# A change to a kernel

A Trainium2 kernel in raw Bass. Each change is traced through the code before it is run; then its result is given, and at the end why.

## The inputs

From the reference program:

~~~python
D_MODEL = 1024
BATCH = 1
SEQ = 1024
DEPTH = 1
BRANCH_WIDTH = D_MODEL // 2
N_BRANCHES = 4
CHUNK = 64
CONV_WIDTH = 4
NORM_EPS = 1e-6
HGRN_HEADS = 4
HGRN_EXPAND = BRANCH_WIDTH // HGRN_HEADS
HGRN_FDIM = HGRN_HEADS * HGRN_EXPAND
HGRN_VDIM = BRANCH_WIDTH
HGRN_VHEAD = HGRN_VDIM // HGRN_HEADS
SSD_DINNER = BRANCH_WIDTH
SSD_HEADDIM = 64
SSD_HEADS = SSD_DINNER // SSD_HEADDIM
SSD_GROUPS = 2
SSD_HPG = SSD_HEADS // SSD_GROUPS
SSD_STATE = 64
SSD_CONV_DIM = SSD_DINNER + 2 * SSD_GROUPS * SSD_STATE
GLA_HEADS = 4
GLA_KDIM = BRANCH_WIDTH // 2
GLA_VDIM = BRANCH_WIDTH
GLA_HEAD_K = GLA_KDIM // GLA_HEADS
GLA_HEAD_V = GLA_VDIM // GLA_HEADS
GLA_GATE_RANK = 16
GLA_GATE_NORMALIZER = 16.0
LRU_WIDTH = BRANCH_WIDTH
LRU_BLOCKS = 8
LRU_BLOCK = LRU_WIDTH // LRU_BLOCKS
LRU_C = 8.0
D_FF = ((8 * D_MODEL // 3 + 255) // 256) * 256
D_IN = sum(IN_SPLITS)
F32 = jnp.float32
_first_inputs = first_inputs
_narrow_inputs = first_inputs
DEPTH_2 = 2
D_HEAD = 64
GRID_W = 64
def setup_inputs(seed=0):
    out = dict(first_inputs(seed))
    for name, value in second_inputs(seed + 1).items():
        if name != "x":
            out[name + "_2"] = value
    return out
def setup_inputs(seed=0):
    import zlib
    import numpy as np
    out = dict(_drawn_inputs(seed))
    spreads = {}
    factors = {'gla_gate_b': 3.336,
     'lru_ba': 8.0,
     'lru_bx': 5.877,
     'norm_e_2': 3.571,
     'gq_a_2': 8.0,
     'gk_a_2': 8.0,
     'rpb_a_2': 4.7,
     'gq_b_2': 8.0,
     'gk_b_2': 8.0,
     'g_cq_2': 8.0,
     'g_ckv_2': 7.996,
     'gq_c_2': 8.0,
     'gk_c_2': 8.0,
     'gq_d_2': 21.64,
     'lam_q1_2': 16.159,
     'lam_k1_2': 34.712,
     'lam_k2_2': 42.564,
     'gk_d_2': 8.0,
     'g_sub_d_2': 8.0}
    for name, (base, spread) in spreads.items():
        noise = np.random.default_rng([zlib.crc32(name.encode()), seed]).standard_normal(out[name].shape)
        drawn = base * np.exp(spread * noise) if base else spread * noise
        out[name] = __import__('jax').numpy.asarray(drawn.astype(out[name].dtype))
    for name, factor in factors.items():
        out[name] = (out[name] * factor).astype(out[name].dtype)
    return out
~~~

## The kernel

This version passes the check below. Parts that the changes do not touch are left out, as marked.

~~~python
from contextlib import ExitStack
import math
import numpy as np
import concourse.bass as bass
from concourse import mybir
F32 = mybir.dt.float32
I32 = mybir.dt.int32
ALU = mybir.AluOpType
ACT = mybir.ActivationFunctionType
AX = mybir.AxisListType
P = 128
D = 1024
# ... lines 13 to 16 left out
HQ, HF, HI, HG = 0, 512, 1024, 1536
SZ, SX, SDT = 2048, 2560, 3328
GQ, GK, GV, GG, GLR = 3336, 3592, 3848, 4360, 4872
LX, LG, MG = 4888, 5400, 5912
DFF = 2816
NF = DFF // P
# ... lines 23 to 28 stand in the diff
for _name, _n in [("nmix", 8), ("nffn", 8), ("nf", 8), ("ne", 8), ("no", 8), ("hnw", 1), ("gnw", 1),
                  ("scw", 24), ("scb", 6), ("lcw", 16), ("lcb", 4), ("ba", 4), ("bx", 4), ("lam", 4),
                  ("gb", 2), ("sd", 4), ("snw", 4), ("dtb", 1), ("alog", 1), ("gqa", 1), ("gka", 1),
# ... lines 32 to 39 left out
CEPS = CNB + 64
CONE = CEPS + 1
NCST = CONE + 1
def build(nc, a):
    with ExitStack() as ctx:
# ... lines 45 to 48 left out
        AR = sb("AR", [P, 29, L])
        WR = sb("WR", [P, 4, 8, P])
        CST = sb("CST", [P, NCST])
        MSK = sb("MSK", [P, NLEV + 1, P], I32)
        PAR = sb("PAR", [P, NPAR])
        SM = sb("SM", [P, 40])
        PS = [ctx.enter_context(nc.psum_tensor(f"ps{i}", [P, L], F32)) for i in range(4)]
# ... lines 56 to 58 left out
        s_dve_step = sem("dve_step")
        s_act_step = sem("act_step")
# ... lines 61 to 87 left out
        s_osq = sem("osq")
# ... lines 89 to 95 left out
        s_hn_done = sem("hn_done")
        s_rope_tmp = sem("rope_tmp")
# ... lines 98 to 100 left out
        s_negmax = sem("negmax")
        s_pexp = sem("pexp")
        s_probs = sem("probs")
        s_qbd = sem("qbd")
# ... lines 105 to 108 left out
        s_kraw = sem("kraw")
        s_od_done = sem("od_done")
        s_lamv = sem("lamv")
        filled = [ctx.enter_context(nc.semaphore(f"filled{i}")) for i in range(4)]
        freed = [ctx.enter_context(nc.semaphore(f"freed{i}")) for i in range(4)]
        w_in = [ctx.enter_context(nc.semaphore(f"w_in{i}")) for i in range(4)]
        def A(i):
            return AR[:, i, :]
# ... lines 117 to 119 left out
        def cm(name, p=P, q=P):
            return CST[0:p, CM[name]:CM[name] + q]
        IDENT = cm("ident")
        QBD = AR[:, 4:6, :].rearrange("p a (r c) -> p (a r) c", c=P)
        MSKF = MSK[:, :, :].rearrange("p a b -> p (a b)").bitcast(F32)
        epsc = CST[:, CEPS:CEPS + 1]
# ... lines 126 to 131 left out
        def bank(name):
            return J[name] % 4
        def turn(name):
            return J[name] // 4 + 1
        block = ctx.enter_context(nc.Block())
        def weave(main, side):
            main, side = iter(main), iter(side)
            for _ in main:
# ... lines 140 to 151 stand in the diff
                n = njobs[0]
# ... lines 153 to 162 left out
            def gemm(name, src, rhs=None, m=P, kp=P, nk=8, dup=False, o0=0, ps=None):
                rhs = rhs or (lambda k: XN[:, k, :])
                if ps is None:
                    pt, n = opn(name)
                    pe.wait_ge(freed[n % 4], n // 4)
                else:
                    pt, n = ps
                wt = weight(src, n, m, kp, nk, dup)
                for h in range(2):
                    for k in range(nk):
                        mm = pe.matmul(pt[o0:o0 + m, h * 512:h * 512 + 512], wt[0:kp, k, 0:m],
                                       rhs(k)[0:kp, h * 512:h * 512 + 512], start=k == 0, stop=k == nk - 1)
                if ps is None:
                    mm.then_inc(filled[n % 4], 1)
# ... lines 177 to 182 left out
            def reduce_job(name, mat, srcs, m=P):
                pt, n = opn(name)
                pe.wait_ge(freed[n % 4], n // 4)
                for h in range(2):
                    for i, s in enumerate(srcs):
                        mm = pe.matmul(pt[0:m, h * 512:h * 512 + 512], mat, s[0:m, h * 512:h * 512 + 512],
                                       start=i == 0, stop=i == len(srcs) - 1)
                mm.then_inc(filled[n % 4], 1)
# ... lines 191 to 434 left out
            cnt = {"hn": 0, "s": 0, "unit": 0}
            def hn(name, mat, m=P):
                pe.wait_ge(freed[bank(name)], turn(name))
                reduce_job(("hn", cnt["hn"]), mat, [A(22)], m)
# ... lines 439 to 450 stand in the diff
                gemm(("ga", p), cols(wie, EG + p * P))
                yield
            def prep_bkv():
# ... lines 454 to 458 left out
                pe.wait_ge(freed[bank(("vb",))], turn(("vb",)))
                transposes(("vbt",), A(27))
# ... lines 461 to 471 stand in the diff
                gemm(("cq", 1), cols(wio, OCQ + P))
# ... lines 473 to 478 left out
                gemm(("kpe",), cols(wio, OKPE, 32), m=32, o0=64)
                pe.wait_ge(s_hn_done, cnt["hn"])
# ... lines 481 to 491 stand in the diff
                yield
                rope(cnt["hn"] - 1, cm("pC", 96, 96), A(10 + h % 2), 96)
                yield
                if h % 2 == 0:
# ... lines 496 to 532 stand in the diff
                            if kind == "A":
# ... lines 534 to 538 left out
                            else:
                                for h in range(2):
                                    mm = pe.matmul(pt[:, h * 512:h * 512 + 512],
# ... lines 542 to 549 stand in the diff
                        pr = A(16 + (b % 2) * nm)
# ... lines 551 to 559 stand in the diff
                        pT = A(20 + b % 2)
                        if kind == "A":
# ... lines 562 to 570 left out
                        else:
                            oo = o0(un)
                            for c in range(NT):
                                mm = pe.matmul(pt[oo:oo + dv, 0:P], v(un, c), pT[:, c * P:c * P + P],
                                               start=c == 0, stop=c == NT - 1)
# ... lines 576 to 626 stand in the diff
            pe.wait_ge(s_normed, 5 * KD)
# ... lines 628 to 630 left out
            mm = pe.matmul(pt[:, 0:2], cm("one", 64), SM[0:64, 30:32], start=True, stop=True)
# ... lines 632 to 644 stand in the diff
# ... lines 645 to 653 left out
        def _(sp):
# ... lines 655 to 660 left out
            def load(w, src, m, kp, nk, dup):
                dst = WR[:, w % 4]
                if len(src.shape) == 2:
                    dst = dst[0:kp, 0, 0:m]
                elif src.shape[1] == 2 and src.shape[2] == 64:
                    dst = dst[:, 0, :].rearrange("p (h c) -> p h c", h=2)
                elif dup:
                    dst = dst.rearrange("p k (two c) -> p k two c", two=2)[:, 0:nk, 0, :]
                    sp.dma_start(dst, src).then_inc(w_dup, 16)
                    dst = WR[:, w % 4].rearrange("p k (two c) -> p k two c", two=2)[:, 0:nk, 1, :]
                    sp.wait_ge(w_dup, 16 * (dups[0] + 1))
                    dups[0] += 1
                else:
                    dst = dst[:, 0:nk, 0:m]
# ... lines 675 to 714 left out
        def _(act):
            done = {}
            def tick(sem):
                done[sem.name] = done.get(sem.name, 0) + 1
                return done[sem.name]
# ... lines 720 to 936 left out
            def ffn(i):
                for j in range(2):
                    ng, nu = n1 + 2 * j, n1 + 2 * j + 1
# ... lines 940 to 953 left out
            cnt = {"hn": 0, "unit": 0, "s": 0, "vs": 0}
            def raw(name, dst, sq, m=P):
# ... lines 956 to 960 left out
                act.wait_ge(s_act_step, tick(s_act_step))
# ... lines 962 to 964 left out
            def root(m=P):
                i = cnt["hn"]
                act.wait_ge(filled[bank(("hn", i))], turn(("hn", i)))
                act.activation(A(23)[0:m, :], PS[bank(("hn", i))][0:m, :], ACT.Sqrt, bias=epsc[0:m])\
# ... lines 969 to 998 stand in the diff
                act.wait_ge(freed[bank(("ga", p))], turn(("ga", p)))
                yield
# ... lines 1001 to 1006 stand in the diff
                for j in range(2):
# ... lines 1008 to 1026 stand in the diff
                act.wait_ge(s_hn_done, cnt["hn"])
                for j in range(2):
                    act.wait_ge(filled[bank(("cq", j))], turn(("cq", j)))
                    t = PS[bank(("cq", j))]
                    act.activation(A(18 + j), t[:, :], ACT.Copy).then_inc(s_act_step, 1)
                    act.wait_ge(s_act_step, tick(s_act_step))
# ... lines 1033 to 1035 left out
                root()
# ... lines 1037 to 1107 stand in the diff
                            c = (b % 2) * 2 + m
                            if kind != "A" and b >= base + 2:
                                act.wait_ge(filled[bank(("T", b - 2))], turn(("T", b - 2)))
                            elif kind != "A" and base >= 2:
                                act.wait_ge(filled[bank(("T", b - 2))], turn(("T", b - 2)))
                            pr = A(16 + (b % 2) * nm + m)
                            cnt["s"] += 1
                            act.wait_ge(s_negmax, cnt["s"])
                            if kind == "A":
                                for rr in range(2):
                                    act.activation(pr[:, rr * 512:rr * 512 + 512], pr[:, rr * 512:rr * 512 + 512], ACT.Exp,
                                         bias=SM[:, 20 + 2 * (b % 2) + rr:21 + 2 * (b % 2) + rr],
                                         accum_out=SM[:, 24 + 2 * (b % 2) + rr:25 + 2 * (b % 2) + rr]).then_inc((s_pexp if rr else s_act_step), 1)
                                    act.wait_ge((s_pexp if rr else s_act_step), tick((s_pexp if rr else s_act_step)))
                            else:
                                act.activation(pr, PS[J[("S", b, m)] % 4][:, :], ACT.Exp, scale=scale,
# ... lines 1124 to 1131 stand in the diff
                        act.activation(A(20 + b % 2), PS[bank(("T", b))][:, :], ACT.Copy)\
                            .then_inc(freed[bank(("T", b))], 1)
# ... lines 1134 to 1161 stand in the diff
            norm(4)
            act.wait_ge(s_normed, 5 * KD)
            act.wait_ge(filled[bank(("lam",))], turn(("lam",)))
            act.activation(SM[:, 32:34], PS[bank(("lam",))][:, 0:2], ACT.Exp)\
                .then_inc(freed[bank(("lam",))], 1)
# ... lines 1167 to 1179 stand in the diff
                    .then_inc(freed[bank(("out", t))], 1)
# ... lines 1181 to 1184 left out
        def _(v):
            done = {}
            def tick(sem):
                done[sem.name] = done.get(sem.name, 0) + 1
                return done[sem.name]
            def TT(o, x, y, op):
                return v.tensor_tensor(o, x, y, op)
# ... lines 1192 to 1195 left out
            def STT(o, x, s, y, op0, op1):
                return v.scalar_tensor_tensor(out=o, in0=x, scalar=s, in1=y, op0=op0, op1=op1)
# ... lines 1198 to 1502 left out
            def rope(x, m=P):
# ... lines 1504 to 1510 left out
                TT(x[0:m, :], x[0:m, :], A(25)[0:m, :], ALU.mult).then_inc(s_dve_step, 1)
                v.wait_ge(s_dve_step, tick(s_dve_step))
                TT(x[0:m, :], x[0:m, :], A(27)[0:m, :], ALU.add).then_inc(s_rope_tmp, 1)
                v.wait_ge(s_rope_tmp, tick(s_rope_tmp))
            def prep_a(p):
                v.wait_ge(s_bias_in, 16 * (p + 1))
                b = A(25 + p % 2)[:, 0:960].rearrange("p (r c) -> p r c", c=64)
# ... lines 1518 to 1523 stand in the diff
                yield
                yield
                yield
            def prep_bkv():
                v.wait_ge(s_tab_in, 32)
                for j in range(2):
                    hn(A(10 + j), par("gkb"))
                    rope(A(10 + j))
# ... lines 1532 to 1541 stand in the diff
                cnt["hn"] += 1
                v.reciprocal(A(23), A(23)).then_inc(s_dve_step, 1)
                v.wait_ge(s_dve_step, tick(s_dve_step))
                STT(A(18), A(18), par("gcq", 0), A(23), ALU.mult, ALU.mult).then_inc(s_dve_step, 1)
                v.wait_ge(s_dve_step, tick(s_dve_step))
                STT(A(19), A(19), par("gcq", 1), A(23), ALU.mult, ALU.mult).then_inc(s_hn_done, 1)
                v.wait_ge(s_hn_done, tick(s_hn_done))
                hn(A(28), par("gckv"))
# ... lines 1550 to 1555 stand in the diff
                yield
                hn(A(10 + h % 2), par("gkc"), 96)
                yield
                rope(A(10 + h % 2), 96)
# ... lines 1560 to 1566 stand in the diff
                yield
                rope(A(8 + h % 2))
                yield
                hn(A(10 + h % 2), par("gkd"))
                yield
                rope(A(10 + h % 2))
                pad_keys(A(10 + h % 2), (A(24), MSKF)[h % 2])
# ... lines 1574 to 1585 stand in the diff
                            v.wait_ge(filled[bank(("S", b, m))], turn(("S", b, m)))
                            t = PS[bank(("S", b, m))]
                            if kind == "A":
# ... lines 1589 to 1604 left out
                                TS(SM[:, 20 + c0:22 + c0], mx, -1.0).then_inc(s_negmax, 1)
                                v.wait_ge(s_negmax, tick(s_negmax))
                            else:
                                v.tensor_reduce(mx[:, 0:1], t[:, :], AX.X, ALU.max).then_inc(s_dve_step, 1)
# ... lines 1609 to 1617 stand in the diff
                        q = slice((u % 8) * P, (u % 8) * P + P)
                        if kind == "D":
                            v.tensor_copy(od[:, q], t[:, 0:P])\
# ... lines 1621 to 1628 stand in the diff
                                    v.tensor_tensor(od[e, q].rearrange("p (r c) -> p r c", r=2),
                                                    t[e, 0:256].rearrange("p (r c) -> p r c", r=2)[:, :, hh * 64:hh * 64 + 64],
                                                    g[e, q].rearrange("p (r c) -> p r c", r=2), ALU.mult)\
                                        .then_inc(s_od_done if hh else s_dve_step, 1)
                                    v.wait_ge(s_od_done if hh else s_dve_step, tick(s_od_done if hh else s_dve_step))
                            else:
                                v.tensor_tensor(od[oo:oo + nv, q], t[oo:oo + nv, 0:P], g[oo:oo + nv, q], ALU.mult)\
                                    .then_inc(s_od_done, 1)
# ... lines 1637 to 1640 left out
                    if s < nu:
# ... lines 1642 to 1659 left out
                        elif kind == "D":
# ... lines 1661 to 1664 left out
                            STT(pr, A(17 + (b % 2) * nm), rc[:, 1:2], pr, ALU.mult, ALU.add).then_inc(s_probs, 1)
                            v.wait_ge(s_probs, tick(s_probs))
                        else:
                            TS(pr, pr, rc[:, 0:1]).then_inc(s_probs, 1)
# ... lines 1669 to 1710 stand in the diff
            TT(SM[:, 29:30], SM[:, 33:34], SM[:, 32:33], ALU.subtract).then_inc(s_dve_step, 1)
            v.wait_ge(s_dve_step, tick(s_dve_step))
            TS(SM[:, 29:30], SM[:, 29:30], -LAM_INIT, None, ALU.add).then_inc(s_dve_step, 1)
            v.wait_ge(s_dve_step, tick(s_dve_step))
            TS(SM[:, 28:29], par("gsub"), 1.0 - LAM_INIT).then_inc(s_dve_step, 1)
# ... lines 1716 to 1728 stand in the diff
# ... lines 1729 to 1850 left out
~~~

## The check

Each version is built for the chip and then run in the instruction-level simulator with its race detector on. The run must end, and the outputs must be finite and agree with the reference within bounds. A version can fail by a data race, a semaphore race, a deadlock, NaN or inf, wrong values, a read of memory that it has not written, or a refusal by the build. The simulator fills memory that was never written with NaN and refuses most reads of bytes that still belong to an earlier tile. The race detector takes semaphore waits and drains, with what follows from them, as order. Queue order serves between TensorE's matmuls and transposes, except in the row-tile case below; on another engine it does not order a compute instruction's write after an earlier compute instruction's read, whatever the distance. It also counts as data races, when nothing orders them, two engines on one PSUM bank and 32-partition quadrant, reads included; two matmuls from different row tiles of one tiling mode into one bank and quadrant; and two Pool instructions in which different Q7 cores both read or both write the same 16 partitions, the cores being counted from each operand's start partition. A wait on an engine's compute instruction covers its earlier compute instructions. Most reads of SBUF or PSUM bytes last written under another tensor's name are refused, padding included.

## Change 1, to the kernel above

~~~diff
--- before.py
+++ after.py
@@ -23,6 +23,8 @@
 EQA, EKA, EVA, EQB, EKB, EVB, EG = 0, 512, 1024, 1536, 2048, 2176, 2304
 OCQ, OCKV, OKPE, OQD, OKD, OVD, OG = 0, 256, 384, 416, 928, 1440, 1952
 LAM_INIT = 0.8 - 0.6 * math.exp(-0.3)
+LAG = 2
+POST = 5
 NLEV = 7
 PC = {}
 _at = 0
@@ -140,12 +142,20 @@
                 next(side, None)
             for _ in side:
                 pass
+        def chain(steps, *preps):
+            for prep in preps:
+                n = 0
+                for _ in prep:
+                    n += 1
+                    yield
+                assert n <= steps
+                for _ in range(steps - n):
+                    yield
         win, wbr, wout, wfi, wfo = a["w_in"][0], a["w_branch"][0], a["w_out"][0], a["w_ffn_in"][0], a["w_ffn_out"][0]
         wie, woe, wio, woo = a["w_in_e_2"][0], a["w_out_e_2"][0], a["w_in_o_2"][0], a["w_out_o_2"][0]
         wcq, wckv = a["w_cq_b_2"][0], a["w_ckv_b_2"][0]
         def cols(w, c0, m=P, k0=0, nk=8):
             return w[k0 * P:(k0 + nk) * P, c0:c0 + m].rearrange("(k p) c -> p k c", p=P)
-        UNITS_A = [("A", p, u) for p in range(4) for u in range(8)]
         @block.tensor
         def _(pe):
             def opn(name):
@@ -439,12 +449,13 @@
                 cnt["hn"] += 1
             def prep_a(p):
                 gemm(("qa", p), cols(wie, EQA + p * P))
+                yield
                 hn(("qa", p), cm("blk64"))
-                yield
                 gemm(("ka", p), cols(wie, EKA + p * P))
+                yield
                 hn(("ka", p), cm("blk64"))
-                yield
                 gemm(("va", p), cols(wie, EVA + p * P))
+                yield
                 pe.wait_ge(freed[bank(("va", p))], turn(("va", p)))
                 transposes(("vat", p), A(27))
                 yield
@@ -461,11 +472,11 @@
                 yield
             def prep_b(p):
                 gemm(("qb", p), cols(wie, EQB + p * P))
+                yield
                 hn(("qb", p), cm("blk64"))
+                gemm(("gb", p), cols(wie, EG + 512 + p * P))
                 yield
                 rope(cnt["hn"] - 1, cm("pB"), A(8 + p % 2))
-                yield
-                gemm(("gb", p), cols(wie, EG + 512 + p * P))
                 yield
             def prep_c0():
                 gemm(("cq", 0), cols(wio, OCQ))
@@ -481,11 +492,14 @@
                 yield
             def prep_c(h):
                 gemm(("qc", h), cols(wcq, h * 96, 96, nk=2), rhs=lambda k: A(18 + k), m=96, nk=2)
+                yield
                 hn(("qc", h), cm("o96", 96, 96), 96)
+                if h % 2 == 0:
+                    gemm(("gc", h // 2), cols(wio, OG + h // 2 * P))
                 yield
                 rope(cnt["hn"] - 1, cm("pC", 96, 96), A(8 + h % 2), 96)
-                yield
                 gemm(("kc", h), cols(wckv, h * 128, 64, nk=1), rhs=lambda k: A(28), m=64, nk=1)
+                yield
                 pe.wait_ge(s_kraw, h + 1)
                 reduce_job(("hn", cnt["hn"]), cm("o96", 96, 96), [A(22)], 96)
                 cnt["hn"] += 1
@@ -496,37 +510,40 @@
                     p = h // 2
                     src = wckv.rearrange("k (h c) -> k h c", c=128)[:, 2 * p:2 * p + 2, 64:128]
                     gemm(("vc", p), src, rhs=lambda k: A(28), nk=1)
+                yield
+                if h % 2 == 0:
                     pe.wait_ge(freed[bank(("vc", p))], turn(("vc", p)))
                     transposes(("vct", p), A(27))
                 yield
-                if h % 2 == 0:
-                    gemm(("gc", h // 2), cols(wio, OG + h // 2 * P))
                 yield
             def prep_d(h):
                 gemm(("qd", h), cols(wio, OQD + h * P))
+                yield
                 hn(("qd", h), cm("blk64"))
+                gemm(("kd", h), cols(wio, OKD + h * P))
                 yield
                 rope(cnt["hn"] - 1, cm("pD"), A(8 + h % 2))
                 yield
-                gemm(("kd", h), cols(wio, OKD + h * P))
                 hn(("kd", h), cm("blk64"))
                 yield
                 rope(cnt["hn"] - 1, cm("pD"), A(10 + h % 2))
-                yield
                 gemm(("vd", h), cols(wio, OVD + h * P))
+                yield
                 pe.wait_ge(freed[bank(("vd", h))], turn(("vd", h)))
                 transposes(("vdt", h), A(27))
                 yield
                 gemm(("gd", h), cols(wio, OG + 512 + h * P))
                 yield
+                yield
             def attend(kind, units, q, k, v, dk, ready, o0, dv):
                 nu = len(units)
-                ready()
                 base = cnt["unit"]
                 nm = 2 if kind == "D" else 1
-                for s in range(nu + 2):
+                for s in range(nu + LAG + 1 + (3 if kind == "D" else 0)):
                     if s < nu:
                         un = units[s]
+                        if un[2] == 0:
+                            ready(un[1])
                         for m in range(nm):
                             pt, n = opn(("S", base + s, m))
                             pe.wait_ge(freed[n % 4], n // 4)
@@ -542,8 +559,8 @@
                                                    q(un)[0:dk, un[2] * P:un[2] * P + P],
                                                    k(un, m)[0:dk, h * 512:h * 512 + 512], start=True, stop=True)
                             mm.then_inc(filled[n % 4], 1)
-                    if 1 <= s <= nu:
-                        b = base + s - 1
+                    if LAG <= s < nu + LAG:
+                        b = base + s - LAG
                         pe.wait_ge(s_probs, b + 1)
                         pt, n = opn(("T", b))
                         pe.wait_ge(freed[n % 4], n // 4)
@@ -551,9 +568,9 @@
                         for c in range(NT):
                             mm = pe.transpose(pt[:, c * P:c * P + P], pr[:, c * P:c * P + P], IDENT)
                         mm.then_inc(filled[n % 4], 1)
-                    if s >= 2:
-                        b = base + s - 2
-                        un = units[s - 2]
+                    if LAG + 1 <= s < nu + LAG + 1:
+                        b = base + s - LAG - 1
+                        un = units[s - LAG - 1]
                         pe.wait_ge(freed[bank(("T", b))], turn(("T", b)))
                         pt, n = opn(("O", b))
                         pe.wait_ge(freed[n % 4], n // 4)
@@ -576,51 +593,48 @@
                         mm.then_inc(filled[n % 4], 1)
                     yield
                 cnt["unit"] += nu
-            def att_a(p):
-                def ready():
+            def att_a():
+                def ready(p):
                     pe.wait_ge(s_qbd, p + 1)
                     pe.wait_ge(s_vs_in, 32 * (p + 1))
-                return attend("A", [("A", p, u) for u in range(8)], lambda un: A(8 + un[1] % 2),
-                              lambda un: A(10 + un[1] % 2), None, 64, ready, None, 64)
-            def att_b(p):
-                def ready():
-                    pe.wait_ge(s_rope_tmp, 2 + p + 1)
+                return attend("A", [("A", p, u) for p in range(4) for u in range(8)], None,
+                              lambda un: A(10 + un[1] % 2), None, None, ready, None, P)
+            def att_b():
+                def ready(h):
+                    pe.wait_ge(s_rope_tmp, 2 + h // 2 + 1)
                     pe.wait_ge(s_kz, 2)
-                    pe.wait_ge(freed[bank(("vbt",))], turn(("vbt",)))
-                units = [("B", 2 * p + j, u) for j in range(2) for u in range(8)]
-                return attend("B", units, lambda un: A(8 + p % 2), lambda un, m: A([10, 18][un[1] % 2] + un[1] // 4),
+                return attend("B", [("B", h, u) for h in range(8) for u in range(8)],
+                              lambda un: A(8 + un[1] // 2 % 2), lambda un, m: A([10, 18][un[1] % 2] + un[1] // 4),
                               lambda un, c: A(12)[:, c * P + un[1] // 4 * 64:c * P + un[1] // 4 * 64 + 64],
                               P, ready, lambda un: (un[1] % 2) * 64, 64)
-            def att_c(h):
-                def ready():
+            def att_c():
+                def ready(h):
                     pe.wait_ge(s_rope_tmp, 6 + 2 * h + 2)
                     pe.wait_ge(freed[bank(("vct", h // 2))], turn(("vct", h // 2)))
-                units = [("C", h, u) for u in range(8)]
-                return attend("C", units, lambda un: A(8 + h % 2), lambda un, m: A(10 + h % 2),
-                              lambda un, c: A(12 + h // 2 % 2)[:, c * P + h % 2 * 64:c * P + h % 2 * 64 + 64],
-                              96, ready, lambda un: (h % 2) * 64, 64)
-            def att_d(h):
-                def ready():
+                return attend("C", [("C", h, u) for h in range(8) for u in range(8)],
+                              lambda un: A(8 + un[1] % 2), lambda un, m: A(10 + un[1] % 2),
+                              lambda un, c: A(12 + un[1] // 2 % 2)[:, c * P + un[1] % 2 * 64:c * P + un[1] % 2 * 64 + 64],
+                              96, ready, lambda un: (un[1] % 2) * 64, 64)
+            def att_d():
+                def ready(h):
                     pe.wait_ge(s_kz, 2 + h + 1)
                     pe.wait_ge(freed[bank(("vdt", h))], turn(("vdt", h)))
-                units = [("D", h, u) for u in range(8)]
-                yield from attend("D", units, lambda un: A(8 + h % 2),
-                                  lambda un, m: (A(10 + h % 2), (A(24), MSKF)[h % 2])[m],
-                                  lambda un, c: A(12 + h % 2)[:, c * P:c * P + P], P, ready, lambda un: 0, 128)
-                pe.wait_ge(s_osq, h + 1)
-                reduce_job(("odn", h), cm("o128"), [A(22)])
-                yield
+                steps = attend("D", [("D", h, u) for h in range(4) for u in range(8)], lambda un: A(8 + un[1] % 2),
+                               lambda un, m: (A(10 + un[1] % 2), (A(24), MSKF)[un[1] % 2])[m],
+                               lambda un, c: A(12 + un[1] % 2)[:, c * P:c * P + P], P, ready, lambda un: 0, 128)
+                for s, _ in enumerate(steps):
+                    yield
+                    if s >= 8 and s % 8 == POST:
+                        h = s // 8 - 1
+                        pe.wait_ge(s_osq, h + 1)
+                        reduce_job(("odn", h), cm("o128"), [A(22)])
             norm(3)
             pe.wait_ge(s_normed, 4 * KD)
             weave(prep_a(0), ())
-            for p in range(3):
-                weave(att_a(p), prep_a(p + 1))
-            weave(att_a(3), ())
+            weave(att_a(), chain(8, prep_a(1), prep_a(2), prep_a(3)))
             weave(prep_bkv(), ())
             weave(prep_b(0), ())
-            for p in range(3):
-                weave(att_b(p), prep_b(p + 1))
-            weave(att_b(3), ())
+            weave(att_b(), chain(16, prep_b(1), prep_b(2), prep_b(3)))
             pe.wait_ge(s_od_done, 32 + 64)
             proj("wout_e", woe, lambda k: A(k), [(0, 8)])
             norm(4)
@@ -632,13 +646,9 @@
             mm.then_inc(filled[n % 4], 1)
             weave(prep_c0(), ())
             weave(prep_c(0), ())
-            for h in range(7):
-                weave(att_c(h), prep_c(h + 1))
-            weave(att_c(7), ())
+            weave(att_c(), chain(8, *[prep_c(h) for h in range(1, 8)]))
             weave(prep_d(0), ())
-            for h in range(3):
-                weave(att_d(h), prep_d(h + 1))
-            weave(att_d(3), ())
+            weave(att_d(), chain(8, *[prep_d(h) for h in range(1, 4)]))
             pe.wait_ge(s_od_done, 32 + 64 + 64 + 4)
             proj("wout_o", woo, lambda k: A(k), [(0, 8)])
             for k in range(4):
@@ -969,30 +979,33 @@
                     .then_inc(freed[bank(("hn", i))], 1)
                 act.wait_ge(freed[bank(("hn", i))], turn(("hn", i)))
                 cnt["hn"] += 1
-            def to_tokens(name, tname, dst):
+            def to_sbuf(name):
                 act.wait_ge(filled[bank(name)], turn(name))
-                act.activation(A(27), PS[bank(name)][:, :], ACT.Copy)\
-                    .then_inc(freed[bank(name)], 1)
+                act.activation(A(27), PS[bank(name)][:, :], ACT.Copy).then_inc(freed[bank(name)], 1)
                 act.wait_ge(freed[bank(name)], turn(name))
-                act.wait_ge(filled[bank(tname)], turn(tname))
-                act.activation(dst, PS[bank(tname)][:, :], ACT.Copy)\
-                    .then_inc(freed[bank(tname)], 1)
-                act.wait_ge(freed[bank(tname)], turn(tname))
+            def to_tokens(name, dst):
+                act.wait_ge(filled[bank(name)], turn(name))
+                act.activation(dst, PS[bank(name)][:, :], ACT.Copy).then_inc(freed[bank(name)], 1)
+                act.wait_ge(freed[bank(name)], turn(name))
             def prep_a(p):
                 if p >= 2:
-                    act.wait_ge(s_od_done, 8 * (p - 1))
+                    act.wait_ge(s_negmax, 8 * (p - 1))
                 act.dma_start(A(25 + p % 2)[:, 0:960], a["rpb"][p]).then_inc(s_bias_in, 16)
                 raw(("qa", p), A(8 + p % 2), A(22))
+                yield
                 root()
-                yield
                 raw(("ka", p), A(10 + p % 2), A(22))
+                yield
                 root()
-                yield
-                to_tokens(("va", p), ("vat", p), A(12 + p % 2))
+                to_sbuf(("va", p))
+                yield
+                to_tokens(("vat", p), A(12 + p % 2))
                 v, vs = tt(A(12 + p % 2)), tt(A(18 + p % 2))
                 act.dma_start(vs[0:64, 0:7, :], v[64:128, 0:7, :]).then_inc(s_vs_in, 16)
                 act.dma_start(vs[64:128, 0:7, :], v[0:64, 1:8, :]).then_inc(s_vs_in, 16)
                 yield
+                if p >= 2:
+                    act.wait_ge(s_od_done, 8 * (p - 1))
                 act.wait_ge(filled[bank(("ga", p))], turn(("ga", p)))
                 act.activation(A(14 + p % 2), PS[bank(("ga", p))][:, :], ACT.Silu)\
                     .then_inc(freed[bank(("ga", p))], 1)
@@ -1001,6 +1014,10 @@
             def tables(which):
                 act.dma_start(A(25), a["rope"][2 * which]).then_inc(s_tab_in, 16)
                 act.dma_start(A(26), a["rope"][2 * which + 1]).then_inc(s_tab_in, 16)
+            def gate(name, dst):
+                act.wait_ge(filled[bank(name)], turn(name))
+                act.activation(dst, PS[bank(name)][:, :], ACT.Silu).then_inc(freed[bank(name)], 1)
+                act.wait_ge(freed[bank(name)], turn(name))
             def prep_bkv():
                 act.wait_ge(s_od_done, 32)
                 tables(0)
@@ -1008,19 +1025,17 @@
                     raw(("kb", j), A(10 + j), A(22))
                     root()
                 act.wait_ge(s_rope_tmp, 2)
-                to_tokens(("vb",), ("vbt",), A(12))
+                to_sbuf(("vb",))
+                to_tokens(("vbt",), A(12))
                 yield
             def prep_b(p):
                 raw(("qb", p), A(8 + p % 2), A(22))
+                yield
                 root()
-                yield
-                yield
                 if p >= 2:
                     act.wait_ge(s_od_done, 32 + 16 * (p - 1))
-                act.wait_ge(filled[bank(("gb", p))], turn(("gb", p)))
-                act.activation(A(14 + p % 2), PS[bank(("gb", p))][:, :], ACT.Silu)\
-                    .then_inc(freed[bank(("gb", p))], 1)
-                act.wait_ge(freed[bank(("gb", p))], turn(("gb", p)))
+                gate(("gb", p), A(14 + p % 2))
+                yield
                 yield
             def prep_c0():
                 tables(1)
@@ -1037,71 +1052,71 @@
                 raw(("ckv",), A(28), A(22))
                 root()
                 act.wait_ge(filled[bank(("kpe",))], turn(("kpe",)))
-                act.activation(MSK[64:96, :, :].rearrange("p a b -> p (a b)").bitcast(F32), PS[bank(("kpe",))][64:96, :], ACT.Copy)\
+                act.activation(MSKF[64:96, :], PS[bank(("kpe",))][64:96, :], ACT.Copy)\
                     .then_inc(freed[bank(("kpe",))], 1)
                 act.wait_ge(freed[bank(("kpe",))], turn(("kpe",)))
                 yield
             def prep_c(h):
+                p = h // 2
                 raw(("qc", h), A(8 + h % 2), A(22), 96)
+                yield
                 root(96)
-                yield
+                if h % 2 == 0:
+                    if p >= 2:
+                        act.wait_ge(s_od_done, 96 + 16 * (p - 1))
+                    gate(("gc", p), A(14 + p % 2))
                 yield
                 act.wait_ge(s_hn_done, cnt["hn"])
                 act.wait_ge(filled[bank(("kc", h))], turn(("kc", h)))
                 t = PS[bank(("kc", h))]
                 kt = A(10 + h % 2)
-                kpe = MSK[64:96, :, :].rearrange("p a b -> p (a b)").bitcast(F32)
                 act.activation(kt[0:64, :], t[0:64, :], ACT.Copy).then_inc(s_act_step, 1)
                 act.wait_ge(s_act_step, tick(s_act_step))
                 act.activation(A(22)[0:64, :], t[0:64, :], ACT.Square)\
                     .then_inc(freed[bank(("kc", h))], 1)
                 act.wait_ge(freed[bank(("kc", h))], turn(("kc", h)))
-                act.activation(kt[64:96, :], kpe, ACT.Copy).then_inc(s_act_step, 1)
+                act.activation(kt[64:96, :], MSKF[64:96, :], ACT.Copy).then_inc(s_act_step, 1)
                 act.wait_ge(s_act_step, tick(s_act_step))
-                act.activation(A(22)[64:96, :], kpe, ACT.Square).then_inc(s_kraw, 1)
+                act.activation(A(22)[64:96, :], MSKF[64:96, :], ACT.Square).then_inc(s_kraw, 1)
                 act.wait_ge(s_kraw, tick(s_kraw))
+                yield
                 root(96)
                 yield
                 yield
                 if h % 2 == 0:
                     act.wait_ge(s_rope_tmp, 6 + 2 * h + 2)
-                    to_tokens(("vc", h // 2), ("vct", h // 2), A(12 + h // 2 % 2))
+                    to_sbuf(("vc", p))
                 yield
                 if h % 2 == 0:
-                    p = h // 2
-                    if p >= 2:
-                        act.wait_ge(s_od_done, 96 + 16 * (p - 1))
-                    act.wait_ge(filled[bank(("gc", p))], turn(("gc", p)))
-                    act.activation(A(14 + p % 2), PS[bank(("gc", p))][:, :], ACT.Silu)\
-                        .then_inc(freed[bank(("gc", p))], 1)
-                    act.wait_ge(freed[bank(("gc", p))], turn(("gc", p)))
+                    to_tokens(("vct", p), A(12 + p % 2))
+                yield
                 yield
             def prep_d(h):
                 if h == 0:
                     act.wait_ge(s_rope_tmp, 6 + 16)
                     tables(2)
                 raw(("qd", h), A(8 + h % 2), A(22))
+                yield
                 root()
-                yield
-                yield
                 raw(("kd", h), A(10 + h % 2), A(22))
+                yield
+                yield
                 root()
                 yield
-                yield
                 act.wait_ge(s_rope_tmp, 22 + 2 * h + 2)
-                to_tokens(("vd", h), ("vdt", h), A(12 + h % 2))
+                to_sbuf(("vd", h))
+                yield
+                to_tokens(("vdt", h), A(12 + h % 2))
                 yield
                 if h >= 2:
                     act.wait_ge(s_od_done, 160 + h - 1)
-                act.wait_ge(filled[bank(("gd", h))], turn(("gd", h)))
-                act.activation(A(14 + h % 2), PS[bank(("gd", h))][:, :], ACT.Silu)\
-                    .then_inc(freed[bank(("gd", h))], 1)
-                act.wait_ge(freed[bank(("gd", h))], turn(("gd", h)))
+                gate(("gd", h), A(14 + h % 2))
+                yield
                 yield
             def attend(kind, nu, scale):
                 base = cnt["unit"]
                 nm = 2 if kind == "D" else 1
-                for s in range(nu + 2):
+                for s in range(nu + LAG + 1 + (3 if kind == "D" else 0)):
                     if s < nu:
                         b = base + s
                         for m in range(nm):
@@ -1124,8 +1139,8 @@
                                      bias=SM[:, 20 + c:21 + c], accum_out=SM[:, 24 + c:25 + c])\
                                     .then_inc(freed[bank(("S", b, m))], 1)
                                 act.wait_ge(freed[bank(("S", b, m))], turn(("S", b, m)))
-                    if 1 <= s <= nu:
-                        b = base + s - 1
+                    if LAG <= s < nu + LAG:
+                        b = base + s - LAG
                         if b >= 2:
                             act.wait_ge(filled[bank(("O", b - 2))], turn(("O", b - 2)))
                         act.wait_ge(filled[bank(("T", b))], turn(("T", b)))
@@ -1134,28 +1149,33 @@
                         act.wait_ge(freed[bank(("T", b))], turn(("T", b)))
                     yield
                 cnt["unit"] += nu
-            def att_d(h):
-                yield from attend("D", 8, 0.125)
-                for u in range(8):
-                    act.wait_ge(freed[bank(("O", cnt["unit"] - 8 + u))], turn(("O", cnt["unit"] - 8 + u)))
-                act.wait_ge(s_hn_done, cnt["hn"])
-                act.activation(A(22), A(28), ACT.Square).then_inc(s_osq, 1)
-                act.wait_ge(s_osq, tick(s_osq))
-                act.wait_ge(filled[bank(("odn", h))], turn(("odn", h)))
-                act.activation(A(23), PS[bank(("odn", h))][:, :], ACT.Sqrt, bias=epsc)\
-                    .then_inc(freed[bank(("odn", h))], 1)
-                act.wait_ge(freed[bank(("odn", h))], turn(("odn", h)))
-                act.wait_ge(s_od_done, 160 + h + 1)
-                yield
+            def att_a():
+                return attend("A", 32, 1.0)
+            def att_b():
+                return attend("B", 64, 0.125)
+            def att_c():
+                return attend("C", 64, 96 ** -0.5)
+            def att_d():
+                base = cnt["unit"]
+                for s, _ in enumerate(attend("D", 32, 0.125)):
+                    yield
+                    if s >= 8 and s % 8 == POST:
+                        h = s // 8 - 1
+                        last = ("O", base + 8 * h + 7)
+                        act.wait_ge(freed[bank(last)], turn(last))
+                        act.wait_ge(s_hn_done, cnt["hn"])
+                        act.activation(A(22), A(4 + h), ACT.Square).then_inc(s_osq, 1)
+                        act.wait_ge(s_osq, tick(s_osq))
+                        act.wait_ge(filled[bank(("odn", h))], turn(("odn", h)))
+                        act.activation(A(23), PS[bank(("odn", h))][:, :], ACT.Sqrt, bias=epsc)\
+                            .then_inc(freed[bank(("odn", h))], 1)
+                        act.wait_ge(freed[bank(("odn", h))], turn(("odn", h)))
+                        act.wait_ge(s_od_done, 160 + h + 1)
             weave(prep_a(0), ())
-            for p in range(3):
-                weave(attend("A", 8, 1.0), prep_a(p + 1))
-            weave(attend("A", 8, 1.0), ())
+            weave(att_a(), chain(8, prep_a(1), prep_a(2), prep_a(3)))
             weave(prep_bkv(), ())
             weave(prep_b(0), ())
-            for p in range(3):
-                weave(attend("B", 16, 0.125), prep_b(p + 1))
-            weave(attend("B", 16, 0.125), ())
+            weave(att_b(), chain(16, prep_b(1), prep_b(2), prep_b(3)))
             for k in range(4):
                 n = J["wout_e"] + 4 + k
                 act.wait_ge(freed[n % 4], n // 4 + 1)
@@ -1167,13 +1187,9 @@
             act.wait_ge(freed[bank(("lam",))], turn(("lam",)))
             weave(prep_c0(), ())
             weave(prep_c(0), ())
-            for h in range(7):
-                weave(attend("C", 8, 96 ** -0.5), prep_c(h + 1))
-            weave(attend("C", 8, 96 ** -0.5), ())
+            weave(att_c(), chain(8, *[prep_c(h) for h in range(1, 8)]))
             weave(prep_d(0), ())
-            for h in range(3):
-                weave(att_d(h), prep_d(h + 1))
-            weave(att_d(3), ())
+            weave(att_d(), chain(8, *[prep_d(h) for h in range(1, 4)]))
             for t in range(NT):
                 act.wait_ge(filled[bank(("out", t))], turn(("out", t)))
                 act.activation(A(16 + t), PS[bank(("out", t))][:, :], ACT.Copy)\
@@ -1518,6 +1534,7 @@
                 m = CST[:, CNB:CNB + 64].rearrange("p (o c) -> p o c", o=1).to_broadcast([P, 15, 64])
                 TT(b, b, m, ALU.add).then_inc(s_dve_step, 1)
                 v.wait_ge(s_dve_step, tick(s_dve_step))
+                yield
                 hn(A(8 + p % 2), par("gqa"))
                 yield
                 hn(A(10 + p % 2), par("gka"))
@@ -1532,10 +1549,10 @@
                     pad_keys(A(10 + j), A(18 + j))
                 yield
             def prep_b(p):
+                yield
                 hn(A(8 + p % 2), par("gqb"))
                 yield
                 rope(A(8 + p % 2))
-                yield
                 yield
             def prep_c0():
                 v.wait_ge(freed[bank(("hn", cnt["hn"]))], turn(("hn", cnt["hn"])))
@@ -1550,6 +1567,7 @@
                 v.wait_ge(s_tab_in, 64)
                 yield
             def prep_c(h):
+                yield
                 hn(A(8 + h % 2), par("gqc"), 96)
                 yield
                 rope(A(8 + h % 2), 96)
@@ -1560,7 +1578,9 @@
                 yield
                 yield
                 yield
+                yield
             def prep_d(h):
+                yield
                 if h == 0:
                     v.wait_ge(s_tab_in, 96)
                 hn(A(8 + h % 2), par("gqd"))
@@ -1574,12 +1594,19 @@
                 yield
                 yield
                 yield
+                yield
             def attend(kind, nu, scale, odst, gate, nv, o0):
                 base = cnt["unit"]
                 nm = 2 if kind == "D" else 1
-                for s in range(nu + 2):
+                for s in range(nu + LAG + 1 + (3 if kind == "D" else 0)):
                     if s < nu:
                         b = base + s
+                        if kind == "A" and s % 8 == 0:
+                            x = A(8 + s // 8 % 2).rearrange("p (r c) -> p r c", c=64)
+                            v.tensor_copy(QBD[0:64, :, 0:64], x[0:64]).then_inc(s_dve_step, 1)
+                            v.wait_ge(s_dve_step, tick(s_dve_step))
+                            v.tensor_copy(QBD[64:128, :, 64:128], x[64:128]).then_inc(s_qbd, 1)
+                            v.wait_ge(s_qbd, tick(s_qbd))
                         mx = SM[:, 34 + 2 * 0:36]
                         c0 = 2 * (b % 2)
                         for m in range(nm):
@@ -1609,9 +1636,9 @@
                                 v.wait_ge(s_dve_step, tick(s_dve_step))
                                 TS(SM[:, 20 + c0 + m:21 + c0 + m], mx[:, 0:1], -scale).then_inc(s_negmax, 1)
                                 v.wait_ge(s_negmax, tick(s_negmax))
-                    if s >= 2:
-                        b = base + s - 2
-                        u = (s - 2)
+                    if LAG + 1 <= s < nu + LAG + 1:
+                        u = s - LAG - 1
+                        b = base + u
                         v.wait_ge(filled[bank(("O", b))], turn(("O", b)))
                         t = PS[bank(("O", b))]
                         oo, od = o0(u), odst(u)
@@ -1621,8 +1648,8 @@
                                 .then_inc(freed[bank(("O", b))], 1)
                             v.wait_ge(freed[bank(("O", b))], turn(("O", b)))
                         else:
-                            v.wait_ge(freed[bank(gate[0])], turn(gate[0]))
-                            g = gate[1]
+                            gname, g = gate(u)
+                            v.wait_ge(freed[bank(gname)], turn(gname))
                             if kind == "A":
                                 for hh in range(2):
                                     e = slice(hh * 64, hh * 64 + 64)
@@ -1669,42 +1696,36 @@
                             v.wait_ge(s_probs, tick(s_probs))
                     yield
                 cnt["unit"] += nu
-            def att_a(p):
-                x = A(8 + p % 2).rearrange("p (r c) -> p r c", c=64)
-                v.tensor_copy(QBD[0:64, :, 0:64], x[0:64]).then_inc(s_dve_step, 1)
-                v.wait_ge(s_dve_step, tick(s_dve_step))
-                v.tensor_copy(QBD[64:128, :, 64:128], x[64:128]).then_inc(s_qbd, 1)
-                v.wait_ge(s_qbd, tick(s_qbd))
-                yield from attend("A", 8, 1.0, lambda u: A(p), (("ga", p), A(14 + p % 2)), P, lambda u: 0)
-            def att_b(p):
-                return attend("B", 16, 0.125, lambda u: A(4 + p), (("gb", p), A(14 + p % 2)), 64,
-                              lambda u: (u // 8) * 64)
-            def att_c(h):
-                p = h // 2
-                return attend("C", 8, 96 ** -0.5, lambda u: A(p), (("gc", p), A(14 + p % 2)), 64,
-                              lambda u: (h % 2) * 64)
-            def att_d(h):
-                yield from attend("D", 8, 0.125, lambda u: A(28), None, P, lambda u: 0)
-                v.wait_ge(freed[bank(("odn", h))], turn(("odn", h)))
-                v.reciprocal(A(23), A(23)).then_inc(s_dve_step, 1)
-                v.wait_ge(s_dve_step, tick(s_dve_step))
-                STT(A(28), A(28), SM[:, 28:29], A(23), ALU.mult, ALU.mult).then_inc(s_dve_step, 1)
-                v.wait_ge(s_dve_step, tick(s_dve_step))
-                v.wait_ge(freed[bank(("gd", h))], turn(("gd", h)))
-                TT(A(4 + h), A(28), A(14 + h % 2), ALU.mult).then_inc(s_od_done, 1)
-                v.wait_ge(s_od_done, tick(s_od_done))
-                yield
+            def att_a():
+                return attend("A", 32, 1.0, lambda u: A(u // 8), lambda u: (("ga", u // 8), A(14 + u // 8 % 2)), P,
+                              lambda u: 0)
+            def att_b():
+                return attend("B", 64, 0.125, lambda u: A(4 + u // 16),
+                              lambda u: (("gb", u // 16), A(14 + u // 16 % 2)), 64, lambda u: (u // 8 % 2) * 64)
+            def att_c():
+                return attend("C", 64, 96 ** -0.5, lambda u: A(u // 16),
+                              lambda u: (("gc", u // 16), A(14 + u // 16 % 2)), 64, lambda u: (u // 8 % 2) * 64)
+            def att_d():
+                steps = attend("D", 32, 0.125, lambda u: A(4 + u // 8), None, P, lambda u: 0)
+                for s, _ in enumerate(steps):
+                    yield
+                    if s >= 8 and s % 8 == POST:
+                        h = s // 8 - 1
+                        v.wait_ge(freed[bank(("odn", h))], turn(("odn", h)))
+                        v.reciprocal(A(23), A(23)).then_inc(s_dve_step, 1)
+                        v.wait_ge(s_dve_step, tick(s_dve_step))
+                        STT(A(4 + h), A(4 + h), SM[:, 28:29], A(23), ALU.mult, ALU.mult).then_inc(s_dve_step, 1)
+                        v.wait_ge(s_dve_step, tick(s_dve_step))
+                        v.wait_ge(freed[bank(("gd", h))], turn(("gd", h)))
+                        TT(A(4 + h), A(4 + h), A(14 + h % 2), ALU.mult).then_inc(s_od_done, 1)
+                        v.wait_ge(s_od_done, tick(s_od_done))
             v.memset(AR[:, 4:6, :], 0.0).then_inc(s_dve_step, 1)
             v.wait_ge(s_dve_step, tick(s_dve_step))
             weave(prep_a(0), ())
-            for p in range(3):
-                weave(att_a(p), prep_a(p + 1))
-            weave(att_a(3), ())
+            weave(att_a(), chain(8, prep_a(1), prep_a(2), prep_a(3)))
             weave(prep_bkv(), ())
             weave(prep_b(0), ())
-            for p in range(3):
-                weave(att_b(p), prep_b(p + 1))
-            weave(att_b(3), ())
+            weave(att_b(), chain(16, prep_b(1), prep_b(2), prep_b(3)))
             residual("wout_e")
             norm(4, "no", XN)
             v.wait_ge(freed[bank(("lam",))], turn(("lam",)))
@@ -1716,13 +1737,9 @@
             v.wait_ge(s_dve_step, tick(s_dve_step))
             weave(prep_c0(), ())
             weave(prep_c(0), ())
-            for h in range(7):
-                weave(att_c(h), prep_c(h + 1))
-            weave(att_c(7), ())
+            weave(att_c(), chain(8, *[prep_c(h) for h in range(1, 8)]))
             weave(prep_d(0), ())
-            for h in range(3):
-                weave(att_d(h), prep_d(h + 1))
-            weave(att_d(3), ())
+            weave(att_d(), chain(8, *[prep_d(h) for h in range(1, 4)]))
             residual("wout_o")
         @block.gpsimd
         def _(pool):
~~~

### Trace

**Step 1. The diff in its order.**
- Constants `LAG = 2`, `POST = 5`; helper `chain`; `UNITS_A` removed.
- PE preps are re-cut, A, C and D into more yields, and some gemms move: `gb`, `gc`, `kd`.
- PE `attend`: `ready` at each `un[2] == 0`, T at `s - LAG`, O one step later, three extra steps for D.
- PE `att_*`: one call per kind; the wait on `vbt` goes; `odn` moves to `s % 8 == POST`.
- ACT: `to_sbuf`, `to_tokens`, `gate`; `prep_a` waits `s_negmax` first and `s_od_done` later; `kpe` becomes `MSKF`; `attend` and `att_d` as on PE, squaring `A(4 + h)`.
- DVE: yields added; QBD copies at `s % 8 == 0`; `gate(u)`, `odst(u)`; D output goes to `A(4 + u//8)`.

**Step 2. Do the preps line up across engines?** `chain` pads each to `steps` and asserts `n <= steps`.
- A: PE 5 yields, ACT 5, DVE 1+1+3 = 5, pad 3.
- B: 3, 3, 3, pad 13.
- C: PE is qc | hn, gc | rope, kc | hn | rope | vc | vct | empty = 8. ACT is raw | root, gc | kc | root | empty | `to_sbuf` | `to_tokens` | empty = 8. DVE has 4+4 = 8.
- D: PE is qd | hn, kd | rope | hn | rope, vd | vdt | gd | empty = 8; ACT 8; DVE 8.

With n = 8, the next prep starts on the next call, so the assert holds and the slots match.

**Step 3. PSUM slots.** Job n waits for job n-4. Without side work, A to C issue S(s), T(s-2), O(s-3): S(s) needs O(s-5), T(s-2) needs S(s-1), O(s-3) needs T(s-3). All are freed in step s-1 or earlier. With side jobs, the second needs S(s), freed by the main part of step s, which needs no side job of that step. D issues S0, S1, T, O, each needing its predecessor of step s-1, or a side job of that step. No cycle from slots alone.

**Step 4. Probability and transpose buffers at lag 2.** `pr = A(16 + (b % 2) * nm)`. ACT's exp of b first waits `filled[bank(("T", b - 2))]`. PE issues T(b-2) in step b after S(b), needing `s_probs >= b - 1`, given by DVE in step b-2. So it arrives without ACT's step b. For A, DVE writes `pr`; its guard lies in lines 1589 to 1604, left out. A filled-wait on T(b-2) would close the same way.
`A(20 + b % 2)`: ACT waits O(b-2) filled before evacuating T(b). For b = 9, step 11, that is O(7), which PE issued in step 10. Closed.

**Step 5. Kind A, p = 2, steps 8 to 12.** The bias DMA into A(25) and the raw into A(8) come after `act.wait_ge(s_negmax, 8 * (p - 1))` = 8. DVE gave value 8 after reading bias and S(7), so S(7) has also read QBD and A(10). `A(12)` and `A(18)` are overwritten at step 11, after ACT waited O(7) in that step's T part. The gate A(14) is overwritten at step 12 after `s_od_done >= 8`; unit 7 ends in DVE step 10.
QBD is rewritten at DVE step 8, after S(7) filled was met in step 7. PE's `ready(1)` waits `s_qbd >= 2` and `s_vs_in >= 64`, both supplied without PE's step 8. Closed.

**Step 6. Kind B, p = 2: can the gate wait hang?** Its side step is 17, with `act.wait_ge(s_od_done, 32 + 16 * (p - 1))` = 48. Unit 15 is evacuated in DVE step 18, one step later. ACT's main step 17 has already run exp(17) and freed T(15). `root()` precedes the wait and frees the hn slot.
PE, step 18: S(18) needs T(15)'s slot, free; T(16) needs O(14)'s slot and probs(16), both present; O(15) has T(16), S(18), gb and hn before it, so it needs hn, free, not gb. DVE reaches step 18 after its hn, fed by that root. It takes the max of S(18), then O(15), and only then the probabilities that need ACT. So 48 arrives and ACT goes on. A hang here would need gb to come before hn in PE's order; it comes after. p = 3 at step 33 is the same with 64.

**Step 7. The dropped `vbt` wait.** Who orders ACT's write of A(12) before PE's O? PE's `hn(("qb", 0))` waits the freed of qb, set by ACT in `raw`, which ACT runs after `to_tokens(("vbt",), A(12))` and its own wait. A wait on an ACT compute instruction covers its earlier compute instructions, so this closes.

**Step 8. Kind C.** prep_c(4) begins at step 24. gc at 25 waits 96 + 16 = 112, reached in DVE step 18. vct at step 30 overwrites A(12), last read by O(15) in step 18. A(8) for h is written at step 8(h-1), after S(8(h-1)) filled, so past the last reader of head h-2. A(27): `to_sbuf` waits `6 + 2 * h + 2`, the second rope. The `MSKF` form covers the same bytes as the replaced expression.

**Step 9. Kind D.** 38 steps; posts follow s = 13, 21, 29, 37 for h = 0..3, so the last head is not lost. All three engines yield before the post, so it runs after side step 5. ACT waits freed of O(8h+7): the copies into `A(4 + h)` are complete. `s_hn_done` frees A(23); the hn reads of A(22) ended before `root` in side step 3, and the next raw is at step 16. `act.wait_ge(s_od_done, 160 + h + 1)` keeps A(23) until DVE has read it.
Gate h = 2 at step 14 waits 161, which post 0 has already reached. vdt h = 2 at step 13 overwrites A(12): ACT has met O(9) filled, O(7) is done. A(24) is padded at step 12, after S(7). `A(4..7)` were last read by the even output projection, whose results `residual("wout_e")` consumes. Next units write A(5) while post 0 works on A(4), so they are disjoint.

**Step 10. In-place and raw waits.** `STT(A(4 + h), A(4 + h), ...)` and the gate multiply are separated by `s_dve_step`; the Trainium skill says same-engine read-after-write needs such a semaphore, and each one has it. `raw(kd)` now follows `root` directly; the Square into A(22) follows root's filled wait on the hn reduction. The wait protecting A(23) may be in `raw`, lines left out; DVE's hn in side step 1 is aligned to meet it.

**Step 11. Unseen users.** A passes `None` for q, v, dk and o0; its branches, in lines 534 to 538 and 562 to 570, are left out, as are DVE's bias indices. The visible `q(un)[0:dk` is in the other branch. Indices by `b` stay valid, since `base + s` runs over the same numbers.

**Step 12. Weighing.** The riskiest new access is B's gate wait one step before its producer; the order `root()` before the wait and hn before gb closes it. No printed line gives a race: overwritten buffers are guarded by `s_negmax`, `s_od_done`, T or O filled. The remaining risk is in the left-out A lines. A pass is forecast.

Verdict before the run: it passes the check (chance of passing: 77 in 100).

### Result

The version passed the check.

## Why change 1 passed

A near version deadlocked:

~~~text
DeadlockException: Deadlock detected!
simulate(): machine quiescent with 6 timeline(s) still parked — deadlock:
  Core 0: DVE waits for ACT, ACT waits for DVE.
  The program has branches, so an instruction said to be still to come may never run.
  Core 0: DVE is stuck at I-14780 (TensorTensor, kernel.py:1201): bias_in (Sem142) is 32 and must be >= 48. ACT I-10752 (DMACopy, kernel.py:987) would add 16, but ACT is stuck at it; 1 more instruction would add to it.
[cut]
~~~

From that version to this one (the hunks that bear on the fault; 4 others are left out):

~~~diff
--- before.py
+++ after.py
@@ -143,7 +143,13 @@
             for _ in side:
                 pass
-        def chain(*preps):
+        def chain(steps, *preps):
             for prep in preps:
-                yield from prep
+                n = 0
+                for _ in prep:
+                    n += 1
+                    yield
+                assert n <= steps
+                for _ in range(steps - n):
+                    yield
         win, wbr, wout, wfi, wfo = a["w_in"][0], a["w_branch"][0], a["w_out"][0], a["w_ffn_in"][0], a["w_ffn_out"][0]
         wie, woe, wio, woo = a["w_in_e_2"][0], a["w_out_e_2"][0], a["w_in_o_2"][0], a["w_out_o_2"][0]
@@ -1167,8 +1173,8 @@
                         act.wait_ge(s_od_done, 160 + h + 1)
             weave(prep_a(0), ())
-            weave(att_a(), chain(prep_a(1), prep_a(2), prep_a(3)))
+            weave(att_a(), chain(8, prep_a(1), prep_a(2), prep_a(3)))
             weave(prep_bkv(), ())
             weave(prep_b(0), ())
-            weave(att_b(), chain(prep_b(1), prep_b(2), prep_b(3)))
+            weave(att_b(), chain(16, prep_b(1), prep_b(2), prep_b(3)))
             for k in range(4):
                 n = J["wout_e"] + 4 + k
@@ -1717,8 +1723,8 @@
             v.wait_ge(s_dve_step, tick(s_dve_step))
             weave(prep_a(0), ())
-            weave(att_a(), chain(prep_a(1), prep_a(2), prep_a(3)))
+            weave(att_a(), chain(8, prep_a(1), prep_a(2), prep_a(3)))
             weave(prep_bkv(), ())
             weave(prep_b(0), ())
-            weave(att_b(), chain(prep_b(1), prep_b(2), prep_b(3)))
+            weave(att_b(), chain(16, prep_b(1), prep_b(2), prep_b(3)))
             residual("wout_e")
             norm(4, "no", XN)
~~~

The place that could most easily break is in `prep_a(p)` for p = 2 and 3. ACT holds `act.wait_ge(s_negmax, 8 * (p - 1))` ahead of the bias DMA, and DVE's side step opens with `v.wait_ge(s_bias_in, 16 * (p + 1))`. DVE raises `s_negmax` once per unit, in its main step, so the prep must not start before eight units of the earlier pair have had their max.

`for _ in range(steps - n):` with `chain(8, ...)` keeps that right. Each prep has 5 yields and gets 3 more, so `prep_a(2)` starts after main step 8 with `s_negmax` at 9 (8 needed), and `prep_a(3)` after main step 16 with 17 (16 needed).

The near version's `yield from prep` packed the preps, so `prep_a(2)` started after main step 5. DVE had then raised `s_negmax` only to 6. ACT waited for 8 and stood at its `DMACopy`; DVE waited for `bias_in` 48 with 32 there, two 16s from p = 0 and 1. DVE could not reach units 6 and 7. The message names these two halts and the `bias_in` count; that ACT's missing value is `s_negmax` is read from the code, as the rest of the message is cut. The rule comes from the code: a wait woven into a side step must be met by steps that the partner engine can reach while the waiting engine stands there. B's gate wait in step 6 of the trace is met one main step later and still passes, since DVE reaches that step without ACT.

On a chip. No chip run of this version is shown, and a pass in the simulator leaves that open.

The trace in hindsight. The forecast was right. Step 2 gives the counts that matter (A has 5 yields and a pad of 3), and step 5 places `prep_a(2)` at step 8 with the `s_negmax` wait of 8 met. Neither step sets that wait against DVE's `bias_in` wait of 48, the one cycle the near run shows, and step 12 ranks B's gate wait as riskiest instead. So the reasons close the real risk only in part.



The pass settles for the checker the doubts of steps 4 and 11 on kind A's left-out branches, and of step 10 on `raw`. The wait that frees A(23) rested on a guess there.

To carry over. When several phases are merged into one interleaved loop, compute for each side step the main step at which it starts, and check that every cross-engine wait in it is met by steps its partner can reach while the waiting engine stands. Check the padding that fixes that start on each engine.
